# A change to a kernel

A Trainium2 kernel in raw Bass. Each change is traced through the code before it is run; then its result is given, and at the end why.

## The inputs

From the reference program:

~~~python
D_MODEL = 1024
BATCH = 1
SEQ = 256
DEPTH = 2
DEC_BATCH = 8
DEC_SEQ = 4
PAST_LEN = 2048
PAGE_SIZE = 128
N_EVEN = (DEPTH + 1) // 2
N_ODD = DEPTH // 2
CONV_W = 4
EPS = 1e-6
D_RNN = D_MODEL
LRU_BLOCKS = 8
LRU_BW = D_RNN // LRU_BLOCKS
LRU_C = 8.0
D_INNER = 2 * D_MODEL
SSD_HEADDIM = 64
SSD_HEADS = D_INNER // SSD_HEADDIM
SSD_GROUPS = 4
SSD_HPG = SSD_HEADS // SSD_GROUPS
SSD_STATE = 128
SSD_CONV_DIM = D_INNER + 2 * SSD_GROUPS * SSD_STATE
SSD_IN_DIM = D_INNER + SSD_CONV_DIM + SSD_HEADS
SSD_CHUNK = 128
N_MEM = 256
MEM_HEADS = 4
MEM_HD = D_MODEL // MEM_HEADS
D_FF = 2816
N_EXPERTS = 8
TOP_K = 2
D_FF_EXPERT = 3584
kernel_name = 'hybrid_rglru_ssd_memxattn_decode_step'
~~~

The reference program's inputs, by name, type and shape:

~~~text
x_prompt: float32 [1, 256, 1024]
x_sample: float32 [8, 4, 1024]
state_lru_h: float32 [1, 8, 1024]
state_lru_conv: float32 [1, 8, 3, 1024]
state_ssd: float32 [1, 8, 32, 64, 128]
state_ssd_conv: float32 [1, 8, 3, 3072]
cache_mem_k: float32 [2, 8, 256, 4, 256]
cache_mem_v: float32 [2, 8, 256, 4, 256]
mem_prompt: float32 [1, 256, 1024]
norm_mix: float32 [2, 1024]
norm_mem: float32 [2, 1024]
norm_memkv: float32 [2, 1024]
norm_ffn: float32 [2, 1024]
norm_final: float32 [1024]
lru_w_in: float32 [1, 1024, 2048]
lru_conv_w: float32 [1, 4, 1024]
lru_conv_b: float32 [1, 1024]
lru_w_a: float32 [1, 8, 128, 128]
lru_b_a: float32 [1, 1024]
lru_w_x: float32 [1, 8, 128, 128]
lru_b_x: float32 [1, 1024]
lru_lam: float32 [1, 1024]
lru_w_out: float32 [1, 1024, 1024]
ssd_w_in: float32 [1, 1024, 5152]
ssd_conv_w: float32 [1, 4, 3072]
ssd_conv_b: float32 [1, 3072]
ssd_dt_bias: float32 [1, 32]
ssd_a_log: float32 [1, 32]
ssd_d: float32 [1, 32]
ssd_norm_g: float32 [1, 2048]
ssd_w_out: float32 [1, 2048, 1024]
mem_w_q: float32 [2, 1024, 1024]
mem_w_k: float32 [2, 1024, 1024]
mem_w_v: float32 [2, 1024, 1024]
mem_w_o: float32 [2, 1024, 1024]
ffn_w1: float32 [1, 1024, 2816]
ffn_w3: float32 [1, 1024, 2816]
ffn_w2: float32 [1, 2816, 1024]
moe_router: float32 [1, 1024, 8]
moe_w1: float32 [1, 8, 1024, 3584]
moe_w3: float32 [1, 8, 1024, 3584]
moe_w2: float32 [1, 8, 3584, 1024]
~~~

## The kernel

This version passes the check below. Parts that the changes do not touch are left out, as marked.

~~~python
from contextlib import ExitStack
import concourse.bass as bass
from concourse import mybir
F32 = mybir.dt.float32
F32R = mybir.dt.float32r
I32 = mybir.dt.int32
ALU = mybir.AluOpType
ACT = mybir.ActivationFunctionType
AX = mybir.AxisListType
P = 128
D = 1024
KD = D // P
# ... lines 13 to 15 left out
NT = SEQ + NB * TS
TOK = [(0, 128), (128, 128), (256, 32)]
# ... lines 18 to 24 left out
GROUPS = 4
# ... lines 26 to 28 left out
KF = FF // P
NE = 8
ROWS_BLOCKS = 3 * NE + 3
FIRST_BLOCK = (1, NE + 2)
FE = 3584
KFE = FE // P
# ... lines 35 to 38 left out
RAW = 7
HL = 7
CPE = 3 * KFE
PRESPLIT = {3: (0, 1), 4: (2,), 5: (3, 4), 6: (5,)}
NPRE = sum(len(ps) for ps in PRESPLIT.values())
THIRD = (D + 2) // 3
# ... lines 45 to 66 left out
def plan():
# ... lines 68 to 74 left out
    first = memory(0)
# ... lines 76 to 144 left out
PLAN = plan()
# ... lines 146 to 154 left out
    at, free = [], {}
# ... lines 156 to 176 left out
NRING = len(RING)
# ... lines 178 to 180 left out
def build_program(nc, t):
    NEED = []
    for _, _, chunks in PLAN:
# ... lines 184 to 187 left out
    for g, (key, eng, _) in enumerate(PLAN):
# ... lines 189 to 197 left out
    ALL_FULL, ALL_FREED = len(PLAN), freed_n["dve"]
    LAST_OF = {BANK[g]: g for g in range(len(PLAN)) if PLAN[g][1]}
    with ExitStack() as ctx:
        def sem(name):
            return ctx.enter_context(nc.semaphore(name))
        base = -(-nc.sbuf_base // 64) * 64
        arena = nc.alloc_sbuf_tensor("arena", [P, (nc.sbuf_usable_end - base) // 4 - 64], F32)
        def at(name, shape, dtype, offset):
            return nc.alloc_sbuf_tensor_at(name, [P] + shape, dtype, offset=offset, align_bytes=4)
# ... lines 207 to 212 left out
        SLOT = KD * NT * 4
        S = [area + i * SLOT for i in range(11)]
        tail = S[10] + SLOT
# ... lines 216 to 222 left out
        def par(name):
            a, n = SMALL[name]
            return small[:, a:a + n]
        ident, tri, ones = par("ident"), par("tri"), par("ones")
        eps = par("eps")
# ... lines 228 to 335 left out
        unread = at("unread", [1], F32, S[2] + 8192 + 128)
# ... lines 337 to 342 left out
        x_tok = at("x_tok", [3, D], F32, S[1])
# ... lines 344 to 347 left out
        o_g = o_e + 3072 + 1152 + 8192
# ... lines 349 to 353 left out
        ye = at("ye", [D], F32, o_g + 8192 + KFE * 1024)
        y_rows = at("y_rows", [6, D], F32, o_g + 8192)
        o_r = o_g + 8192 + KFE * 1024 + 4096
        lg = at("lg", [3, NE], F32, o_r)
        cmp1 = at("cmp1", [3, NE, NE], F32, o_r + 128)
        cmp2 = at("cmp2", [3, NE, NE], F32, o_r + 896)
        rank = at("rank", [3, NE], F32, o_r + 1664)
        m1 = at("m1", [3, NE], F32, o_r + 1760)
        m2 = at("m2", [3, NE], F32, o_r + 1856)
        v12 = at("v12", [4, 3], F32, o_r + 1952)
        pos = at("pos", [3, NE], F32, o_r + 2048)
        row = at("row", [3, NE], F32, o_r + 2144)
        far = at("far", [2, 3, NE], F32, o_r + 2240)
        msk = at("msk", [3, NE], F32, o_r + 2432)
        own_row = at("own_row", [2, 3], F32, o_r + 2528)
        row_i = at("row_i", [2, 3], I32, o_r + 2592)
        g12 = at("g12", [2, 3], F32, o_r + 2656)
        ss = at("ss", [3], F32, o_r + 2720)
        rms = at("rms", [3], F32, o_r + 2752)
        inv = at("inv", [3], F32, o_r + 2784)
# ... lines 374 to 383 stand in the diff
        x_in = sem("x_in")
        mem_in = [sem(f"mem_in{i}") for i in range(2)]
        warm = sem("warm")
        prev_in = sem("prev_in")
# ... lines 388 to 396 left out
        full = sem("full")
# ... lines 398 to 425 left out
        yh_done = sem("yh_done")
        yl_done = sem("yl_done")
# ... lines 428 to 463 left out
        ysq_done = sem("ysq_done")
        msk_done = sem("msk_done")
        sel_done = sem("sel_done")
        xp_done = sem("xp_done")
# ... lines 468 to 473 stand in the diff
        row_done = sem("row_done")
        rows_out = sem("rows_out")
        rows_back = [sem(f"rows_back{m}") for m in range(3)]
        sum_done = sem("sum_done")
        ss_done = sem("ss_done")
        rms_done = sem("rms_done")
        class Pass:
            def __init__(self, c):
                def s(name):
                    return sem(f"{name}_{c}")
# ... lines 484 to 490 left out
                self.xl = s("e_xl")
# ... lines 492 to 495 left out
                self.gl = s("e_gl")
                self.ye = s("e_ye")
                self.y_out = s("e_y_out")
                self.y_free = s("e_y_free")
# ... lines 500 to 505 stand in the diff
        for j in range(KD):
            for c in range(-(-KF * j // 8) - (1 if KF * j % 8 else 0), -(-KF * (j + 1) // 8)):
                CHUNK_GROUP[NEED[KEY["f2", 0]] - -(-KF // 8) + c] = KEY["f2", j]
        for l in range(2):
# ... lines 510 to 570 left out
        def _(sp):
            sp.dma_start(memx_g[:, 0:MEM_HALF], t["mem"][:, 0:MEM_HALF]).then_inc(mem_in[0], 16)
            def keys_home(l):
                if l == 0:
                    sp.wait_ge(full, KEY["v", 1, 1, 1] + 1)
                    sp.wait_ge(y_done, KD)
                else:
                    sp.wait_ge(y_done, KD + GROUPS)
                    sp.wait_ge(full, KEY["state", 1, GROUPS - 1] + 1)
                first = NEED[KEY["s scores", l, 0]] - 2
                for k in range(first, first + HOMES):
                    sp.dma_start(landing_place(k), t["stream"][k, :, :]).then_inc(landing(k)[0], 16)
            for i in range(NSTAT):
                kind, n = PLACE[i]
                if TAKER[i] == KEY["xbc", SOON_AT]:
                    sp.wait_ge(full, KEY["f2", KD - 1] + 1)
# ... lines 587 to 593 left out
                if kind == "split":
                    sp.wait_ge(full, CHUNK_GROUP[CHUNK_OF[SPLIT_BEFORE[i]]] + 1)
                elif n >= RAW:
# ... lines 597 to 599 left out
                    else:
                        sp.wait_ge(full, TAKER[before] + 1)
# ... lines 602 to 627 left out
        def _(act):
# ... lines 629 to 669 left out
            def token_rows(first, last):
                for i in range(first, last):
                    rows, m, cols = TOK[i % 3][1], i % 3, i // 3 * 512
# ... lines 673 to 863 left out
            def gates(c0, n):
                for c in range(c0, c0 + n):
                    b = ready(("z", c), NT)
                    for i in range(SOON):
                        if 1152 * (c + 1) > 18432 - 4096 * (i + 1):
                            act.wait_ge(full, KEY["y off", i // 2] + 1)
# ... lines 870 to 872 left out
            act.activation(dec[:, :, :], dec[:, :, :], ACT.Exp).then_inc(dec_done, 1)
            act.activation(cdec[:, :], last_dec[:, :], ACT.Exp).then_inc(dec_done, 1)
            act.activation(dec4[:, :], dec4[:, :], ACT.Exp)
            act.activation(ea4[:, :], acs4[:, :], ACT.Exp)
            act.activation(mt4[:, :], mt4[:, :], ACT.Exp).then_inc(ex_done, 1)
            b = ready("s decay", NB * HEADS)
            act.wait_ge(silu_done, NXBC)
            act.activation(sdec[:, :], b, ACT.Exp).then_inc(act_freed, 1)
            gates(0, 1)
            b = ready(("bt", 2), P)
            act.activation(bt4[:, :], b, ACT.Copy).then_inc(act_freed, 1)
            act.wait_ge(zero_done, 3)
            act.activation(own(cm, GROUPS), by_sequence(bc[:, 4:8, SEQ:NT]), ACT.Copy).then_inc(sh_done, 1)
            gates(1, 3)
            def send(b):
                hi_upto(AHEAD[KEY["s state", b, GROUPS - 1]])
                for half in range(2):
                    k = 2 * (b % 2) + half
                    act.wait_ge(sn_done, 4 * b + 2 * half + 2)
                    act.dma_start(t["out_ssd_s"][b, half], s_new[k][:, :]).then_inc(state_out[k], 16)
# ... lines 893 to 897 left out
            for tt, (c0, n) in enumerate(TOK[:2]):
                b = ready(("bt", tt), rows=n)
                act.activation(bt[0:n, :], b, ACT.Copy).then_inc(act_freed, 1)
                def state_part(hb):
# ... lines 902 to 904 left out
                    act.activation(eb[:, :], b, ACT.Exp).then_inc(act_freed, 1)
# ... lines 906 to 909 left out
                for hb in range(8):
                    k = tt * 8 + hb
                    b = ready(("ab", tt, hb), 4 * n, n)
                    if k >= 4:
                        act.wait_ge(full, KEY["y", (k - 4) // 8, (k - 4) % 8] + 1)
# ... lines 915 to 922 left out
                if tt == 0:
                    for g in range(GROUPS):
                        b = ready(("state", 0, g))
                        act.activation(s_a[:, g * 512:(g + 1) * 512], b, ACT.Copy).then_inc(act_freed, 1)
# ... lines 927 to 929 left out
            act.activation(grt[:, :], b, ACT.Sqrt, bias=eps[:, 0:1], scale=GROUPS / DI).then_inc(act_freed, 1)
            for g in range(GROUPS):
                act.wait_ge(y_done, KD + g + 1)
                act.activation(y_hi[:, 4 * g:4 * g + 4, :], y[:, 4 * g:4 * g + 4, :], ACT.Copy) \
                    .then_inc(yh_done, 1)
# ... lines 935 to 945 left out
            def experts(c):
                s = PASSES[c]
                def hi(e, p):
                    slot = (NRING + p) % RAW
                    first = 16 * ((NRING + p) // RAW) if c == 0 else REST_USES + 16 * (p // RAW)
                    act.wait_ge(s.landed[slot], e * (16 * CPE // RAW) + first + 16)
                    act.wait_ge(s.used, e * CPE + p + 1)
                    act.activation(w_hi[:, (NSPLIT + p) % HL, :], raw[:, slot, :], ACT.Copy) \
                        .then_inc(s.hi, 1)
                nv = VIRTUAL[c][1]
                def rows_hi(done):
                    for half in range(2):
                        act.wait_ge(s.gather, done + half + 1)
                        act.activation(xe_hi[:, half * 512:half * 512 + 512], ps[:, half, :], ACT.Copy) \
# ... lines 960 to 965 stand in the diff
                    def ahead(n):
                        nonlocal done
                        while done < min(n, CPE):
                            hi(e, done)
                            done += 1
                    ahead(HL - 1)
                    act.wait_ge(s.used, e * CPE + HL)
                    act.wait_ge(s.y_free, e + 1)
                    act.activation(ye[:, :], ps[:, 5:7, :], ACT.Copy).then_inc(s.ye, 1)
                    for f in range(FB):
                        ahead(8 * f + 4 + HL - 1)
                        act.wait_ge(s.used, e * CPE + 8 * f + 4 + HL)
                        act.wait_ge(s.g, e * FB + f + 1)
                        act.activation(sil[:, f % 2, :], ps[:, f % 2, :], ACT.Silu).then_inc(s.silu, 1)
                        if f >= 1:
                            ahead(8 * f + 4 + HL)
                            act.wait_ge(s.turn, e * FB + f)
                            act.activation(gt_hi[:, 4 * f - 4:4 * f, :], ps[:, 4, :], ACT.Copy) \
                                .then_inc(s.gh, 1)
                    ahead(8 * FB + 2 + HL - 1)
                    act.wait_ge(s.turn, e * FB + FB)
                    act.activation(gt_hi[:, 4 * FB - 4:4 * FB, :], ps[:, 4, :], ACT.Copy).then_inc(s.gh, 1)
                    ahead(8 * FB + 16 + HL - 1)
                    rows_hi(2 * e + 2)
                    ahead(CPE)
                if c == 0:
# ... lines 992 to 1007 stand in the diff
                act.activation(rms[0:n, m:m + 1], ss[0:n, m:m + 1], ACT.Sqrt, bias=eps[0:n, 0:1], scale=1.0 / D) \
                    .then_inc(rms_done, 1)
            for m, (c0, n) in enumerate(TOK):
                act.wait_ge(fin_done, m + 1)
                act.dma_start(t["out_x"][c0:c0 + n, :], y_rows[0:n, 2 * m + 1, :]).then_inc(x_out, 16)
            act.wait_ge(x_out, 48)
        @block.vector
        def _(dve):
            ptr, steps = [0], [0]
            def lo_upto(n):
                while ptr[0] < min(n, NSPLIT):
# ... lines 1019 to 1021 left out
                    dve.tensor_tensor(w_lo[:, o % HL, :], landing_place(k),
                                      w_hi[:, o % HL, :].bitcast(F32), ALU.subtract).then_inc(lo_done, 1)
# ... lines 1024 to 1028 left out
            def ready(key, n=512, rows=P):
                g = KEY[key]
                lo_upto(behind(g))
                dve.wait_ge(full, g + 1)
# ... lines 1033 to 1036 left out
            def link(ins):
                steps[0] += 1
                ins.then_inc(chain, 1)
                dve.wait_ge(chain, steps[0])
            def lo_half(dst, src, hi, done):
                dve.tensor_tensor(dst, src, hi.bitcast(F32), ALU.subtract).then_inc(done, 1)
            def scaled_lo(lo, src, gain, hi, j, count):
                dve.wait_ge(hh_done, count)
                dve.scalar_tensor_tensor(lo[:, j, :], src[:, j, :], gain[:, j:j + 1], hi[:, j, :].bitcast(F32),
                                         ALU.mult, ALU.subtract).then_inc(hl_done, 1)
            def inverse(n):
                link(dve.reciprocal(rs[:, :], rt[:, :]))
                dve.engine_nop().then_inc(rs_done, 1)
            def low_rows(i):
                n, m, cols = TOK[i % 3][1], i % 3, i // 3 * 512
# ... lines 1052 to 1054 left out
            def residual(key, gain, count=None):
                for j in range(KD):
                    b = ready(key + (j,), NT)
                    dve.tensor_tensor(x[:, j, :], x[:, j, :], b, ALU.add).then_inc(dve_freed, 1)
                    if gain is not None and j:
                        scaled_lo(h_lo, x, gain, h_hi, j - 1, count + j)
                    if (key, j) == (("mem out", 1), 1):
                        lo_upto(NSPLIT)
                        dve.wait_ge(lo_done, NSPLIT)
                        dve.engine_nop().then_inc(PASSES[0].lo, RAW)
                    for p in PRESPLIT.get(j, ()) if key == ("mem out", 1) else ():
                        dve.wait_ge(PASSES[0].hi, p + 1)
                        dve.tensor_tensor(w_lo[:, (NSPLIT + p) % HL, :], raw[:, (NRING + p) % RAW, :],
                                          w_hi[:, (NSPLIT + p) % HL, :].bitcast(F32), ALU.subtract) \
                            .then_inc(PASSES[0].lo, 1)
# ... lines 1070 to 1076 left out
            def softplus(z, n, turn):
                dve.scalar_tensor_tensor(sp[:, 0, 0:n], z, -1.0, z, ALU.mult, ALU.max).then_inc(sp_abs, 1)
                dve.wait_ge(sp_exp, turn)
                dve.tensor_scalar(sp[:, 2, 0:n], sp[:, 1, 0:n], 1.0, None, ALU.add).then_inc(sp_sum, 1)
# ... lines 1081 to 1090 left out
            def conv_tile(out, src, tmp, w, done):
# ... lines 1092 to 1098 left out
                dve.scalar_tensor_tensor(out[:, SEQ:NT].rearrange("p (b w) -> p b w", w=TS),
                                         samples(src[:, PS0:PADW], TS + CW - 1, k, TS), w[:, k:k + 1],
                                         samples(tmp[:, PS0:PADW], TS + CW - 1, 0, TS),
                                         ALU.mult, ALU.add).then_inc(done, 1)
# ... lines 1103 to 1112 left out
            dve.engine_nop().then_inc(rs_done, 1)
            def key_tile(l, j, ahead=None):
                g = KEY["k", l, j]
                lo_upto(behind(g) if ahead is None else ahead)
                dve.wait_ge(full, g + 1)
# ... lines 1118 to 1382 left out
            for tt, (c0, n) in enumerate(TOK[:2]):
# ... lines 1384 to 1390 left out
                dve.engine_nop().then_inc(dve_freed, 1)
# ... lines 1392 to 1396 left out
                def mix(hb):
# ... lines 1398 to 1404 left out
                    if tt == 1:
                        act_read(("state ab", hb))
                        if hb:
                            dve.wait_ge(full, KEY["y", 1, hb - 1] + 1)
# ... lines 1409 to 1432 left out
            for g in range(GROUPS + 1):
                if g < GROUPS:
# ... lines 1435 to 1440 left out
                    dve.engine_nop().then_inc(dve_freed, 1)
                if g:
                    tiles = slice(4 * g - 4, 4 * g)
                    dve.wait_ge(yh_done, KD + g)
# ... lines 1445 to 1448 left out
            for g in range(GROUPS):
                b = ready(("state", 1, g))
                dve.tensor_tensor(s_b[:, g * 512:(g + 1) * 512], s_a[:, g * 512:(g + 1) * 512], b,
                                  ALU.add).then_inc(sb_done, 1)
                dve.engine_nop().then_inc(dve_freed, 1)
# ... lines 1454 to 1470 left out
            dve.engine_nop().then_inc(dve_freed, 1)
# ... lines 1472 to 1481 left out
            dve.tensor_tensor(msk[:, :, :], m1[:, :, :], m2[:, :, :], ALU.add).then_inc(msk_done, 1)
# ... lines 1483 to 1488 left out
            dve.tensor_tensor(xt_lo[:, :, 0:2], columns, xt_hi[:, :, 0:2].bitcast(F32), ALU.subtract) \
                .then_inc(sel_done, 1)
            low_rows(3)
            b = ready("pos", 3 * NE)
            link(dve.tensor_copy(pos[:, :, :].rearrange("p a m -> p (a m)"), b))
            dve.engine_nop().then_inc(dve_freed, 1)
            for m, (_, n) in enumerate(TOK):
                dve.scalar_tensor_tensor(sel0[0:n, m, :], par("iota")[0:n, :], pos[0:n, m, 0:1],
                                         msk[0:n, m, 0:1].broadcast_to([n, P]), ALU.is_equal, ALU.mult) \
                    .then_inc(sel_done, 1)
            for i in (4, 5):
                low_rows(i).then_inc(sel_done, 1)
# ... lines 1501 to 1512 stand in the diff
                off = first - (THIRD * third - 2)
                dve.wait_ge(full, ALL_FULL + third + 1)
                if third == 0:
# ... lines 1516 to 1521 stand in the diff
                dve.tensor_scalar(far[:, 0, :, :], pos[:, :, :], P - 0.5, float(NE * P), ALU.is_gt, ALU.mult)
                link(dve.tensor_scalar(far[:, 1, :, :], pos[:, :, :], 2 * P - 0.5, float((NE - 1) * P),
                                       ALU.is_gt, ALU.mult))
                link(dve.tensor_tensor(row[:, :, :], row[:, :, :], far[:, 0, :, :], ALU.add))
                link(dve.tensor_tensor(row[:, :, :], row[:, :, :], far[:, 1, :, :], ALU.add))
                dve.tensor_tensor(far[:, 0, :, :], m1[:, :, :], row[:, :, :], ALU.mult)
                link(dve.tensor_tensor(far[:, 1, :, :], m2[:, :, :], row[:, :, :], ALU.mult))
                link(dve.tensor_reduce(own_row[:, :, :], far[:, :, :, :], AX.X, ALU.add))
                dve.tensor_copy(row_i[:, :, :], own_row[:, :, :]).then_inc(row_done, 1)
                dve.tensor_copy(cmax_i[:, :], cmax[:, :]).then_inc(cnt_done, 1)
            def normed_rows(m):
                n = TOK[m][1]
                dve.scalar_tensor_tensor(htok[0:n, m, :], x_tok[0:n, m, :], rs_tok[0:n, m:m + 1], g_ffn_row[0:n, :],
                                         ALU.mult, ALU.mult).then_inc(dve_freed, 1)
            def gate_weights():
# ... lines 1537 to 1543 stand in the diff
                def lo(e, p):
                    dve.wait_ge(s.hi, e * CPE + p + 1)
                    dve.tensor_tensor(w_lo[:, (NSPLIT + p) % HL, :], raw[:, (NRING + p) % RAW, :],
                                      w_hi[:, (NSPLIT + p) % HL, :].bitcast(F32), ALU.subtract) \
                        .then_inc(s.lo, 1)
                v0, nv = VIRTUAL[c]
                if c:
                    dve.engine_nop().then_inc(s.lo, RAW)
                dve.engine_nop().then_inc(s.g, 2)
                dve.engine_nop().then_inc(s.gl, 1)
                dve.engine_nop().then_inc(s.y_free, 1)
                def rows_lo(done):
                    for half in range(2):
                        cols = slice(half * 512, half * 512 + 512)
                        dve.wait_ge(s.xh, done + half + 1)
                        lo_half(xe_lo[:, cols], ps[:, half, :], xe_hi[:, cols], s.xl)
                rows_lo(0)
                def expert(e, done, between=()):
                    def ahead(n):
                        nonlocal done
                        while done < min(n, CPE):
                            lo(e, done)
                            done += 1
                    def turned(f):
                        dve.wait_ge(s.gh, e * FB + f + 1)
                        lo_half(gt_lo[:, 4 * f:4 * f + 4, :], ps[:, 4, :].rearrange("p (a m) -> p a m", a=4),
                                gt_hi[:, 4 * f:4 * f + 4, :], s.gl)
                    for other in between:
                        ahead(done + 1)
                        other()
                    for f in range(FB):
                        if f >= 1:
                            ahead(8 * f + 4 + HL - 1)
                            turned(f - 1)
                        ahead(8 * f + 8 + HL - 1)
                        dve.wait_ge(s.used, e * CPE + 8 * f + 8 + HL)
                        dve.wait_ge(s.silu, e * FB + f + 1)
                        dve.tensor_tensor(ge[:, f % 2, :], sil[:, f % 2, :], ps[:, 2 + f % 2, :], ALU.mult) \
                            .then_inc(s.g, 1)
                    ahead(8 * FB + 2 + HL - 1)
                    turned(FB - 1)
                    ahead(8 * FB + 16 + HL - 1)
                    rows_lo(2 * e + 2)
# ... lines 1587 to 1608 stand in the diff
                link(dve.reciprocal(inv[0:n, m:m + 1], rms[0:n, m:m + 1]))
                dve.scalar_tensor_tensor(y_rows[0:n, 2 * m + 1, :], x_tok[0:n, m, :], inv[0:n, m:m + 1],
                                         g_row[0:n, :], ALU.mult, ALU.mult).then_inc(fin_done, 1)
        @block.tensor
        def _(pe):
            opened, used = [0], [0]
            def claim(key, n=512, rows=P):
# ... lines 1616 to 1626 left out
            def close(ins):
                ins.then_inc(full, 1)
# ... lines 1629 to 1796 left out
            def rows_of_x(first, last):
                for i in range(first, last):
                    c0, n = TOK[i % 3]
# ... lines 1800 to 1810 left out
            first = NEED[KEY["f2", 0]] - -(-KF // 8)
# ... lines 1812 to 1857 left out
            def token_major(tt):
                c0, n = TOK[tt]
# ... lines 1860 to 1919 left out
            for tt, (c0, n) in enumerate(TOK[:2]):
# ... lines 1921 to 1950 left out
                for hb in range(10):
# ... lines 1952 to 1962 left out
                    if tt == 1:
                        if hb == 0:
                            pe.wait_ge(act_freed, FREED[KEY["state", 0, GROUPS - 1]][1])
# ... lines 1966 to 1992 left out
            for g in range(GROUPS):
                pe.wait_ge(yl_done, KD + g + 1)
                for j in range(2):
                    for k in range(4 * g, 4 * g + 4):
                        hi, lo = weights(k0 + 2 * j + k // 8)
                        cols = slice(k % 8 * P, (k % 8 + 1) * P)
# ... lines 1999 to 2020 left out
            def keep_clock(out, times):
                pe.wait_ge(PASSES[0].lo, RAW + 1)
# ... lines 2023 to 2040 left out
            def experts(c):
                s = PASSES[c]
                def rows_of(first, last):
                    for j in range(first, last):
                        a = pe.transpose(ps[:, j // 4, (j % 4) * P:(j % 4 + 1) * P], xs[:, j * P:(j + 1) * P], ident)
                    if last % 4 == 0:
                        a.then_inc(s.gather, 1)
                def gather(e):
                    pe.wait_ge(s.rows, 16 * e + 16 * c)
                    rows_of(0, 4)
# ... lines 2051 to 2058 stand in the diff
                    for third in range(3):
                        settled(5 + third)
                        cols = slice(THIRD * third, THIRD * (third + 1))
                        for m, (_, n) in enumerate(TOK):
                            if third == 0:
                                pe.wait_ge(sel_done, m + 2)
                            elif m:
                                pe.wait_ge(sel_done, m + 4)
                            a = pe.matmul(ps[:, 5 + third, 0:THIRD], sel0[0:n, m, :], xt_hi[0:n, m, cols],
                                          start=(m == 0), stop=False)
                            if third == 0 and m == 0:
                                a.then_inc(s.used, HL)
                            a = pe.matmul(ps[:, 5 + third, 0:THIRD], sel0[0:n, m, :], xt_lo[0:n, m, cols],
                                          start=False, stop=(m == 2))
                        a.then_inc(full, 1)
# ... lines 2074 to 2077 left out
                    pe.wait_ge(dve_freed, ALL_FREED + 2)
                    rows_of(2, 4)
                    rows_of(4, 5)
                    pe.wait_ge(dve_freed, ALL_FREED + 3)
# ... lines 2082 to 2087 stand in the diff
                        for c4 in range(4):
                            p = 8 * f + 4 * which + c4
                            k = (NSPLIT + p) % HL
                            if p in (0, 2):
                                pe.wait_ge(s.xl, 2 * e + p // 2 + 1)
                            pe.wait_ge(s.lo, e * CPE + p + 1 + RAW)
                            for kk in range(2):
                                ka, w = 2 * c4 + kk, slice(kk * 512, (kk + 1) * 512)
                                a = mm3(out, xe_hi[:, ka * P:(ka + 1) * P], xe_lo[:, ka * P:(ka + 1) * P],
                                        w_hi[:, k, w], w_lo[:, k, w], ka == 0, ka == KD - 1)
                            a.then_inc(s.used, 1)
# ... lines 2099 to 2110 left out
                    pe.wait_ge(s.ye, e + 1)
                    for kt_ in range(KFE):
# ... lines 2113 to 2119 left out
                        pe.wait_ge(s.lo, e * CPE + p + 1 + RAW)
                        for nb in range(2):
                            w = slice(nb * 512, (nb + 1) * 512)
                            a = mm3(ps[:, 5 + nb, :], gt_hi[:, kt_, :], gt_lo[:, kt_, :], w_hi[:, k, w], w_lo[:, k, w],
                                    kt_ == 0, kt_ == KFE - 1)
# ... lines 2125 to 2135 stand in the diff
            def add_squares(i, sq):
                n = sq.shape[-1]
                for j in range(1, KD):
                    pool.wait_ge(sq_done, KD * (i + 1) + j + 1)
# ... lines 2140 to 2146 left out
            pool.wait_ge(full, KEY["mem norm"] + 1)
# ... lines 2148 to 2176 left out
            def zero_attention(l):
                pool.wait_ge(full, KEY["norm", 3 * l + 1] + 1)
                pool.memset(qm[:, :], 0.0).then_inc(zero_done, 1)
                pool.wait_ge(full, KEY["q", l, KD - 1] + 1)
                pool.memset(pm[:, :, :], 0.0).then_inc(zero_done, 1)
            pool.wait_ge(y_done, KD)
            pool.wait_ge(full, KEY["v", 1, 1, 1] + 1)
# ... lines 2184 to 2189 left out
            pool.wait_ge(full, KEY["mem out", 0, KD - 1] + 1)
# ... lines 2191 to 2213 left out
            pool.wait_ge(full, KEY["dt"] + 1)
# ... lines 2215 to 2219 left out
            def decayed(b):
                for half in range(2):
# ... lines 2222 to 2225 left out
                    pool.tensor_tensor(s_new[k][:, :].rearrange("p (h f) -> p h f", f=64),
                                       landing_place(i).rearrange("p (h f) -> p h f", f=64),
                                       sdec[:, b * HEADS + 16 * half:b * HEADS + 16 * half + 16]
                                       .unsqueeze(2).broadcast_to([P, 16, 64]), ALU.mult).then_inc(sn_dec, 1)
            for b in range(NB):
                decayed(b)
            for tt, (_, n) in enumerate(TOK[:2]):
                pool.wait_ge(xt_done, 4 * (tt + 1))
                pool.wait_ge(dec_done, 1)
                if tt:
                    pool.wait_ge(full, KEY["state", tt - 1, GROUPS - 1] + 1)
# ... lines 2237 to 2240 left out
                if tt == 1:
                    pool.wait_ge(dec_done, 2)
                    pool.wait_ge(full, KEY["y", 1, 7] + 1)
# ... lines 2244 to 2247 left out
            pool.wait_ge(sb_done, GROUPS)
# ... lines 2249 to 2253 left out
            pool.wait_ge(full, KEY["ssd out", KD - 1] + 1)
# ... lines 2255 to 2260 left out
            pool.wait_ge(row_done, 1)
            for m, (_, n) in enumerate(TOK):
                pool.wait_ge(dve_freed, ALL_FREED + 3 + m + 1)
                for k in range(2):
                    pool.indirect_dma_start(x_rows, bass.IndirectOffsetOnAxis(row_i[0:n, k, m:m + 1], 0),
                                            htok[0:n, m, :], None).then_inc(rows_out, 16)
            pool.wait_ge(rows_out, 96)
            def experts(c):
                s = PASSES[c]
# ... lines 2270 to 2275 stand in the diff
                    after = t["x_rows"][bass.ds(e + (first + 1), 1), :, :].rearrange("a p n -> p (a n)")
                    pool.dma_start(xs[:, :], after).then_inc(s.rows, 16)
                    pool.wait_ge(s.ye, e + 1)
                    before = t["y_rows"][bass.ds(e + (first - 1), 1), :, :].rearrange("a p n -> p (a n)")
# ... lines 2280 to 2303 stand in the diff
    s = np.zeros((P, NSMALL), np.float32)
    def put(name, v):
        at, n = SMALL[name]
        v = np.asarray(v)
# ... lines 2308 to 2351 left out
def stream_inputs(np, a):
# ... lines 2353 to 2356 left out
    def flat(w):
        w = columns(w)
        n, _, k = w.shape
        w = w.reshape(n, P, k // P, P).transpose(0, 2, 1, 3).reshape(-1, 8, P, P)
        return w.transpose(0, 2, 1, 3).reshape(-1, P, CH)
    def rows(w):
# ... lines 2363 to 2373 left out
    parts = memory(0) + [columns(a["lru_w_in"][0])]
# ... lines 2375 to 2442 left out
~~~

## The check

Each version is built for the chip and then run in the instruction-level simulator with its race detector on. The run must end, and the outputs must be finite and agree with the reference within bounds. A version can fail by a data race, a semaphore race, a deadlock, NaN or inf, wrong values, a read of memory that it has not written, or a refusal by the build. The simulator fills memory that was never written with NaN and refuses most reads of bytes that still belong to an earlier tile. The race detector takes semaphore waits and drains, with what follows from them, as order. Queue order serves between TensorE's matmuls and transposes, except in the row-tile case below; on another engine it does not order a compute instruction's write after an earlier compute instruction's read, whatever the distance. It also counts as data races, when nothing orders them, two engines on one PSUM bank and 32-partition quadrant, reads included; two matmuls from different row tiles of one tiling mode into one bank and quadrant; and two Pool instructions in which different Q7 cores both read or both write the same 16 partitions, the cores being counted from each operand's start partition. A wait on an engine's compute instruction covers its earlier compute instructions. Most reads of SBUF or PSUM bytes last written under another tensor's name are refused, padding included.

## Change 1, to the kernel above

~~~diff
--- before.py
+++ after.py
@@ -374,10 +374,24 @@
         rms_tok = at("rms_tok", [3], F32, o_r + 2816)
         rs_tok = at("rs_tok", [3], F32, o_r + 2848)
         sel0 = at("sel0", [3, P], F32R, o_g)
+        sel7 = at("sel7", [3, P], F32, o_g + 4096)
+        sel_t = at("sel_t", [NT], F32R, tail)
+        ye_hi = at("ye_hi", [D], F32R, o_g)
+        ye_lo = at("ye_lo", [D], F32R, o_g + 4096)
+        made_0 = at("made_0", [3, D], F32, S[3])
+        made_1 = at("made_1", [2, D], F32, S[0])
+        made_2 = at("made_2", [D], F32, S[3] + 69632)
+        made = [[made_0[:, m, :] for m in range(3)], [made_1[:, 0, :], made_1[:, 1, :], made_2[:, :]]]
+        known = [at(f"known{i}", [2, 3], F32, o_r + 3104 + 32 * i) for i in range(2)]
+        g_part = [at(f"g_part{i}", [2, 3], F32, o_r + 3168 + 32 * i) for i in range(2)]
+        row_f = [at(f"row_f{i}", [2, 3], F32, o_r + 3232 + 32 * i) for i in range(2)]
+        row_part = [at(f"row_part{i}", [2, 3], I32, o_r + 3296 + 32 * i) for i in range(2)]
+        g7_parts = at("g7_parts", [2, 3], F32, o_r + 3360)
+        g7 = at("g7", [3], F32, o_r + 3392)
         rs_slot = at("rs_slot", [1], F32, o_r + 2880)
         cmax = at("cmax", [1], F32, o_r + 3008)
         cmax_i = at("cmax_i", [1], I32, o_r + 3072)
-        assert o_r + 3104 <= S[3] + 69632 and S[3] + 69632 + 4 * D <= tail
+        assert o_r + 3424 <= S[3] + 69632 and S[3] + 69632 + 4 * D <= tail
         assert S[2] + 7168 >= S[1] + 16 * D
         ps = ctx.enter_context(nc.psum_tensor("ps", [P, 8, 512], F32))
         small_in = sem("small_in")
@@ -468,6 +482,7 @@
         xpe_done = sem("xpe_done")
         cnt_done = sem("cnt_done")
         fin_done = sem("fin_done")
+        x_tok_done = sem("x_tok_done")
         zeros_set = sem("zeros_set")
         rows_zero = sem("rows_zero")
         g_in = sem("g_in")
@@ -500,6 +515,10 @@
         PASSES = [Pass(c) for c in range(2)]
         REST_USES = 16 * sum(place == ("split", 0) for place in PLACE)
         VIRTUAL = [(0, NE), (NE, 2 * NE)]
+        LAST_EARLY, FIRST_LATE = NE * P - 0.5, FIRST_BLOCK[1] * P - 0.5
+        Y_DONE = KD + GROUPS
+        HALVES = [(0, 0), (1, 0), (0, 1), (1, 1), (2, 0), (2, 1)]
+        HALF_BANK = {(0, 0): 0, (0, 1): 1, (1, 0): 2, (1, 1): 3, (2, 0): 4, (2, 1): 7}
         block = ctx.enter_context(nc.Block())
         STATE_CHUNK = [NEED[KEY["y off", i // 2]] - 2 + i % 2 for i in range(2 * NB)]
         CHUNK_GROUP = list(TAKER)
@@ -960,6 +979,8 @@
                             .then_inc(s.xh, 1)
                 rows_hi(0)
                 if c == 0:
+                    act.wait_ge(full, ALL_FULL + 4)
+                    act.activation(sel_t[:, :], ps[:, 4, 0:NT], ACT.Copy).then_inc(x_tok_done, 1)
                     act.wait_ge(xp_done, 1)
                     act.activation(v12[:, 3, :], v12[:, 2, :], ACT.Exp).then_inc(xpe_done, 1)
                 def expert(e, done):
@@ -992,16 +1013,23 @@
                     expert(0, NPRE)
                 with act.Fori(1 - c, nv) as e:
                     expert(e, 0)
-                act.wait_ge(s.used, nv * CPE + HL)
-                act.wait_ge(s.y_free, nv + 1)
-                act.activation(ye[:, :], ps[:, 5:7, :], ACT.Copy).then_inc(s.ye, 1)
+                if c:
+                    act.wait_ge(s.used, nv * CPE + HL)
+                    act.wait_ge(s.y_free, nv + 1)
+                    act.activation(ye[:, :], ps[:, 5:7, :], ACT.Copy).then_inc(s.ye, 1)
             experts(0)
             over = overflow(act)
+            act.activation(unread[:, :], eps[:, 0:1], ACT.Sqrt)
+            act.wait_ge(PASSES[0].used, NE * CPE + HL)
+            for half in range(2):
+                act.activation(ye_hi[:, half * 512:half * 512 + 512], ps[:, 5 + half, :], ACT.Copy) \
+                    .then_inc(yh_done, 1)
             with act.If(over > P):
                 experts(1)
+                act.wait_ge(sum_done, 12)
                 act.nop()
             for m, (c0, n) in enumerate(TOK):
-                act.wait_ge(sum_done, m + 1)
+                act.wait_ge(sum_done, (4, 4, 6)[m])
                 act.activation(y_rows[0:n, 2 * m, :], x_tok[0:n, m, :], ACT.Square,
                                accum_out=ss[0:n, m:m + 1]).then_inc(ss_done, 1)
                 act.wait_ge(ss_done, m + 1)
@@ -1501,12 +1529,10 @@
             b = ready("cnt", NE)
             link(dve.tensor_reduce(cmax[:, :], b, AX.X, ALU.max))
             dve.engine_nop().then_inc(dve_freed, 1)
-            dve.tensor_tensor(cmp1[:, :, 0, :], m1[:, :, :], lg[:, :, :], ALU.mult)
-            link(dve.tensor_tensor(cmp1[:, :, 1, :], m2[:, :, :], lg[:, :, :], ALU.mult))
-            dve.tensor_reduce(v12[:, 0, :], cmp1[:, :, 0, :], AX.X, ALU.add)
-            link(dve.tensor_reduce(v12[:, 1, :], cmp1[:, :, 1, :], AX.X, ALU.add))
-            link(dve.tensor_tensor(v12[:, 2, :], v12[:, 1, :], v12[:, 0, :], ALU.subtract))
-            dve.tensor_tensor(v12[:, 2, :], v12[:, 2, :], rs_tok[:, :], ALU.mult).then_inc(xp_done, 1)
+            for m, (_, n) in enumerate(TOK):
+                dve.scalar_tensor_tensor(sel7[0:n, m, :], par("iota")[0:n, :], pos[0:n, m, NE - 1:NE],
+                                         msk[0:n, m, NE - 1:NE].broadcast_to([n, P]), ALU.is_equal, ALU.mult) \
+                    .then_inc(sel_done, 1)
             dve.wait_ge(g_in, 32)
             for third in range(3):
                 first, last = max(0, THIRD * third - 2), THIRD * (third + 1) - 2
@@ -1516,6 +1542,13 @@
                     link(dve.tensor_copy(rs_slot[:, :], ps[:, 5, 0:1]))
                 dve.scalar_tensor_tensor(xs[:, first:last], ps[:, 5 + third, off:THIRD], rs_slot[:, 0:1],
                                          g_ffn_row[:, first:last], ALU.mult, ALU.mult).then_inc(dve_freed, 1)
+            def two_logits():
+                dve.tensor_tensor(cmp1[:, :, 0, :], m1[:, :, :], lg[:, :, :], ALU.mult)
+                link(dve.tensor_tensor(cmp1[:, :, 1, :], m2[:, :, :], lg[:, :, :], ALU.mult))
+                dve.tensor_reduce(v12[:, 0, :], cmp1[:, :, 0, :], AX.X, ALU.add)
+                link(dve.tensor_reduce(v12[:, 1, :], cmp1[:, :, 1, :], AX.X, ALU.add))
+                link(dve.tensor_tensor(v12[:, 2, :], v12[:, 1, :], v12[:, 0, :], ALU.subtract))
+                dve.tensor_tensor(v12[:, 2, :], v12[:, 2, :], rs_tok[:, :], ALU.mult).then_inc(xp_done, 1)
             def own_rows():
                 dve.tensor_tensor(row[:, :, :], pos[:, :, :], par("ebase").unsqueeze(1).broadcast_to([P, 3, NE]),
                                   ALU.add)
@@ -1537,7 +1570,28 @@
                 dve.wait_ge(xpe_done, 1)
                 link(dve.tensor_scalar(v12[:, 0, :], v12[:, 3, :], 1.0, None, ALU.add))
                 link(dve.reciprocal(g12[:, 0, :], v12[:, 0, :]))
-                dve.tensor_tensor(g12[:, 1, :], g12[:, 0, :], v12[:, 3, :], ALU.mult)
+                link(dve.tensor_tensor(g12[:, 1, :], g12[:, 0, :], v12[:, 3, :], ALU.mult))
+            def parts():
+                dve.tensor_tensor(g7_parts[:, 0, :], m1[:, :, NE - 1], g12[:, 0, :], ALU.mult)
+                link(dve.tensor_tensor(g7_parts[:, 1, :], m2[:, :, NE - 1], g12[:, 1, :], ALU.mult))
+                dve.tensor_tensor(g7[:, :], g7_parts[:, 0, :], g7_parts[:, 1, :], ALU.add)
+                dve.tensor_scalar(known[0][:, :, :], own_row[:, :, :], LAST_EARLY, None, ALU.is_lt)
+                link(dve.tensor_scalar(known[1][:, :, :], own_row[:, :, :], FIRST_LATE, None, ALU.is_gt))
+                for i in range(2):
+                    dve.tensor_tensor(g_part[i][:, :, :], g12[:, :, :], known[i][:, :, :], ALU.mult)
+                    link(dve.scalar_tensor_tensor(row_f[i][:, :, :], own_row[:, :, :], 1.0 - 2 * P, known[i][:, :, :],
+                                                  ALU.add, ALU.mult))
+                    dve.tensor_scalar(row_part[i][:, :, :], row_f[i][:, :, :], 2.0 * P - 1, None, ALU.add) \
+                        .then_inc(row_done, 1)
+            def add_rows(i, done):
+                for m, (_, n) in enumerate(TOK):
+                    dve.wait_ge(rows_back[m], 32 * (i + 1))
+                    for k in range(2):
+                        a = dve.scalar_tensor_tensor(x_tok[0:n, m, :], made[k][m][0:n, :], g_part[i][0:n, k, m:m + 1],
+                                                     x_tok[0:n, m, :], ALU.mult, ALU.add)
+                        link(a)
+                        if done:
+                            dve.engine_nop().then_inc(sum_done, 1)
             def experts(c):
                 s = PASSES[c]
                 links = [0]
@@ -1587,22 +1641,26 @@
                     ahead(CPE)
                 if c == 0:
                     dve.wait_ge(act_freed, FREED[KEY["ht", 5]][1])
-                    expert(0, NPRE, [own_rows] + [lambda m=m: normed_rows(m) for m in range(3)] + [gate_weights])
+                    expert(0, NPRE, [two_logits, own_rows] + [lambda m=m: normed_rows(m) for m in range(3)]
+                           + [gate_weights, parts])
                 with dve.Fori(1 - c, nv) as e:
                     expert(e, 0)
             experts(0)
             over = overflow(dve)
+            add_rows(0, False)
+            for half in range(2):
+                cols = slice(half * 512, half * 512 + 512)
+                dve.wait_ge(yh_done, Y_DONE + half + 1)
+                lo_half(ye_lo[:, cols], ps[:, 5 + half, :], ye_hi[:, cols], yl_done)
+            for i, (m, half) in enumerate(HALVES):
+                n, cols = TOK[m][1], slice(half * 512, half * 512 + 512)
+                dve.wait_ge(full, ALL_FULL + 4 + i + 1)
+                dve.scalar_tensor_tensor(x_tok[0:n, m, cols], ps[0:n, HALF_BANK[m, half], :], g7[0:n, m:m + 1],
+                                         x_tok[0:n, m, cols], ALU.mult, ALU.add).then_inc(sum_done, 1)
             with dve.If(over > P):
                 experts(1)
+                add_rows(1, True)
                 dve.nop()
-            for m, (_, n) in enumerate(TOK):
-                dve.wait_ge(rows_back[m], 32)
-                for k in range(2):
-                    a = dve.scalar_tensor_tensor(x_tok[0:n, m, :], y_rows[0:n, 2 * m + k, :], g12[0:n, k, m:m + 1],
-                                                 x_tok[0:n, m, :], ALU.mult, ALU.add)
-                    if k == 0:
-                        link(a)
-                a.then_inc(sum_done, 1)
             dve.wait_ge(g_in, 32)
             for m, (_, n) in enumerate(TOK):
                 dve.wait_ge(rms_done, m + 1)
@@ -2051,8 +2109,7 @@
                     rows_of(4, 8)
                 nv = VIRTUAL[c][1]
                 if c:
-                    pe.wait_ge(PASSES[0].ye, VIRTUAL[0][1] + 1)
-                    pe.wait_ge(PASSES[0].xl, 2 * (VIRTUAL[0][1] + 1))
+                    pe.wait_ge(sum_done, 6)
                     pe.matmul(ps[:, 5, 0:P], ident, ident, start=True, stop=True).then_inc(s.used, HL)
                     gather(0)
                 else:
@@ -2082,6 +2139,10 @@
                     rows_of(5, 8)
                     for b in (2, 3, 4):
                         settled(b)
+                    pe.wait_ge(sel_done, 9)
+                    for m, (c0, n) in enumerate(TOK):
+                        a = pe.transpose(ps[:, 4, c0:c0 + n], sel7[0:n, m, :], ident[0:n, 0:n])
+                    a.then_inc(full, 1)
                 with pe.Fori(0, nv) as e:
                     def up(f, which):
                         out = ps[:, 2 * which + f % 2, :]
@@ -2125,11 +2186,19 @@
                         a.then_inc(s.used, 1)
             experts(0)
             over = overflow(pe)
+            pe.wait_ge(x_tok_done, 1)
+            pe.wait_ge(PASSES[0].xl, 2 * (VIRTUAL[0][1] + 1))
+            for m, half in HALVES:
+                c0, n = TOK[m]
+                cols = slice(half * 512, half * 512 + 512)
+                pe.wait_ge(yl_done, Y_DONE + half + 1)
+                out = ps[0:n, HALF_BANK[m, half], :]
+                pe.matmul(out, sel_t[:, c0:c0 + n], ye_hi[:, cols], start=True, stop=False)
+                pe.matmul(out, sel_t[:, c0:c0 + n], ye_lo[:, cols], start=False, stop=True).then_inc(full, 1)
             with pe.If(over > P):
                 experts(1)
                 pe.wait_ge(PASSES[1].xl, 2 * (VIRTUAL[1][1] + 1))
                 pe.nop()
-            pe.wait_ge(PASSES[0].xl, 2 * (VIRTUAL[0][1] + 1))
             pe.nop()
         @block.gpsimd
         def _(pool):
@@ -2270,6 +2339,7 @@
                 nv, first = VIRTUAL[c][1], FIRST_BLOCK[c]
                 if c:
                     pool.wait_ge(PASSES[0].gather, 2 * (VIRTUAL[0][1] + 1))
+                    pool.wait_ge(sum_done, 6)
                     pool.dma_start(xs[:, :], t["x_rows"][first, :, :]).then_inc(s.rows, 16)
                 with pool.Fori(0, nv) as e:
                     pool.wait_ge(s.gather, 2 * e + 2)
@@ -2280,24 +2350,25 @@
                     pool.dma_start(before, ye[:, :]).then_inc(s.y_out, 16)
                     pool.wait_ge(s.y_out, 16 * e + 16)
                     pool.sem_inc(s.y_free, 1)
-                pool.wait_ge(s.ye, nv + 1)
-                pool.dma_start(t["y_rows"][first + nv - 1, :, :], ye[:, :]).then_inc(s.y_out, 16)
-                pool.wait_ge(s.y_out, 16 * (nv + 1))
-            def bring_back(blocks):
-                made = t["y_rows"][0:blocks, :, :].rearrange("v p d -> (v p) d")
+                if c:
+                    pool.wait_ge(s.ye, nv + 1)
+                    pool.dma_start(t["y_rows"][first + nv - 1, :, :], ye[:, :]).then_inc(s.y_out, 16)
+                    pool.wait_ge(s.y_out, 16 * (nv + 1))
+            def bring_back(i, blocks):
+                rows = t["y_rows"][0:blocks, :, :].rearrange("v p d -> (v p) d")
                 for m, (_, n) in enumerate(TOK):
                     for k in range(2):
-                        pool.indirect_dma_start(y_rows[0:n, 2 * m + k, :], None, made,
-                                                bass.IndirectOffsetOnAxis(row_i[0:n, k, m:m + 1], 0)) \
+                        pool.indirect_dma_start(made[k][m][0:n, :], None, rows,
+                                                bass.IndirectOffsetOnAxis(row_part[i][0:n, k, m:m + 1], 0)) \
                             .then_inc(rows_back[m], 16)
             experts(0)
+            pool.wait_ge(row_done, 3)
+            bring_back(0, NE)
             over = overflow(pool)
             with pool.If(over > P):
                 experts(1)
-                bring_back(ROWS_BLOCKS - 1)
-                pool.nop()
-            with pool.Else():
-                bring_back(FIRST_BLOCK[1] - 1)
+                pool.wait_ge(sum_done, 6)
+                bring_back(1, ROWS_BLOCKS - 1)
                 pool.nop()
             pool.nop()
 def small_inputs(np, a):
~~~

### Trace

1. Inventory, in diff order.
 - Tensors: sel7, sel_t, ye_hi/ye_lo at `o_g`, made_0/1/2, and small parts from `o_r + 3104` to 3424.
 - Semaphore `x_tok_done`, and constants HALVES and HALF_BANK (banks 0, 1, 2, 3, 4, 7).
 - ACT: after `rows_hi(0)`, a copy of bank 4 to sel_t precedes the `xp_done` wait. The last ye copy is kept only for c = 1. ye_hi is made from banks 5 and 6, and the sum_done thresholds change.
 - DVE: the logit block leaves its early place and becomes `two_logits`; three sel7 builds take its place. `parts` and `add_rows` are added.
 - DVE: the between list becomes `[two_logits, own_rows] + ... + [gate_weights, parts]`. Half updates of x_tok follow the pass.
 - PE: sel7 transposes into bank 4, twelve closing matmuls, and new waits.
 - Pool: last-block store only for c = 1, `bring_back(i, blocks)` through row_part, and waits on row_done and sum_done.

2. Space. SLOT = 8 * 288 * 4 = 9216, so `tail` = S[3] + 8 * 9216 = S[3] + 73728. made_2 spans S[3] + 69632 for 4096 bytes and ends exactly at `tail`. The small tensors are 24 bytes on 32-byte spacing: known 3104/3136, g_part 3168/3200, row_f 3232/3264, row_part 3296/3328, g7_parts 3360, g7 3392 to 3404. None overlaps another, and cmax_i ends at 3076. The previous occupants of S[0], S[3] and `tail` are in left-out lines.

3. sel7. Rows 0:n are written by DVE for m = 0, 1, 2, each incrementing sel_done. Is the threshold 9 right? The xt_lo step printed gives 1, the sel0 builds give 3, `low_rows(4)` and `low_rows(5)` give 2: total 6. Adding three gives 9. PE's `wait_ge(sel_done, 9)` covers all three builds, and each transpose reads only rows 0:n. The count agrees.

4. Bank 4. PE transposes write 128 + 128 + 32 = 288 columns, inside one bank, float32 in and out. `full` stands at ALL_FULL + 3 after the thirds and reaches ALL_FULL + 4, the value ACT waits for. The six closing halves then give ALL_FULL + 5 to + 10, matching `ALL_FULL + 4 + i + 1` for i = 0..5. These values close.

5. sel7 and sel0 lie in the 8192 bytes before y_rows. ye_hi is written only after `PASSES[0].used` reaches NE * CPE + HL, so every expert matmul has completed. ye_lo waits for yh_done. PE's reads of them wait for yl_done at Y_DONE + half + 1. Closing matmuls into banks 0 and 1 follow `xl` at 18, which is 2 from `rows_lo(0)` plus 8 * 2. The Trainium skill's PSUM page requires guarding per bank and quadrant; these waits guard banks 0 and 1, and banks 5 and 6 are not written by this block.

6. Index arithmetic of `parts`. With P = 128, row_f = (own_row - 255) * known, then 255 is added: a known row keeps its number and an unknown one becomes 255, with g_part 0. LAST_EARLY = 1023.5 matches 8 gathered blocks. row_done becomes 1 from own_rows and 3 after parts; Pool waits for 1, then 3. Nothing wrong here.

7. The moved logits. ACT in `experts(0)` runs, in queue order: `rows_hi(0)`; `wait_ge(full, ALL_FULL + 4)`; the sel_t copy; `wait_ge(xp_done, 1)`; the Exp into v12[:, 3]; and only then the call `expert(0, NPRE)`. Who now increments xp_done? The only printed increment is the last line of `two_logits` on DVE. Previously that line ran before the thirds, so ACT's wait was met early.

8. When does DVE reach `two_logits`? After `rows_lo(0)` and the FREED wait, `expert(0, NPRE, [two_logits, ...])` runs
 `for other in between: ahead(done + 1); other()`.
 NPRE = 2 + 1 + 2 + 1 = 6, so done starts at 6. The first trip calls `ahead(7)`: 6 < min(7, 84) holds, so `lo(0, 6)` is issued first. Its first line is `dve.wait_ge(s.hi, e * CPE + p + 1)`, that is s.hi >= 7. Only afterwards comes `two_logits`.

9. Who brings s.hi to 7? The presplit part covers p = 0..5: DVE's own printed presplit waits are `PASSES[0].hi, p + 1`, so s.hi has no offset and is 6 after p = 5. Could ACT have issued p = 6 ahead of the xp_done wait? ACT's `expert` starts with done = NPRE = 6, so p = 6 belongs to it. There `ahead(HL - 1)` is `ahead(6)` and issues nothing. The first `hi(0, 6)` comes in the f = 0 trip through `ahead(10)`. That lies behind `act.wait_ge(xp_done, 1)` in ACT's queue.

10. Can anything release either side? ACT stands at xp_done >= 1, which needs `two_logits`. DVE stands at s.hi >= 7, which needs `hi(0, 6)` after ACT's wait. The Trainium skill's page on PSUM says ScalarE and VectorE queues are strict FIFO, so neither passes its own wait. PE cannot help: its `s.used` increment by HL = 7 would satisfy `hi(0, 6)` (used >= 7), but that instruction is never reached. PE itself stops once it needs s.lo for p = 6: `wait_ge(s.lo, 6 + 1 + RAW)` = 14, while s.lo is RAW + 6 = 13. Pool waits on row_done, since own_rows comes after two_logits. The cycle is closed.

11. Check against the old order: own_rows was the first entry, with the same `ahead(7)`. Then xp_done was already 1, ACT could take Exp and enter expert, and s.hi reached 7. So the same `ahead` was harmless there, and the move creates the cycle. It is in the unconditional part of pass 0 and does not depend on overflow or data.

12. Remaining places. With k = 0 and k = 1 both linked in `add_rows`, the x_tok updates are ordered. sum_done is 6 after the halves, and 12 after `add_rows(1, True)`, matching ACT's wait of 12. These matter only beyond the stop.

13. Forecast: the ACT/DVE cycle over xp_done and s.hi is met on every schedule before the first expert's seventh weight piece is used. No certain earlier fault stands in the printed lines. The run is expected to stop with engines waiting on each other.

Verdict before the run: it deadlocks (chance of passing: 3 in 100).

### Result

The version deadlocked.

~~~text
DeadlockException: Deadlock detected!
simulate(): machine quiescent with 30 timeline(s) still parked — deadlock:
  core 0 I-15592: parked on SemWait { wait: SyncWait { sync_type: semaphore, id: 225, ant_name: Some("e_lo_0"), wait_mode: sem_ge_reg, wait_value: None, wait_reg: Some("PE_tmp_15589") }, receive_overhead_ns: 29 }
  core 0 I-17747: parked on SemWait { wait: SyncWait { sync_type: semaphore, id: 216, ant_name: Some("row_done"), wait_mode: sem_ge_imm, wait_value: Some(1), wait_reg: None }, receive_overhead_ns: 8 }
  core 0 I-17927: parked on SemWait { wait: SyncWait { sync_type: semaphore, id: 225, ant_name: Some("e_lo_0"), wait_mode: sem_ge_reg, wait_value: None, wait_reg: Some("SP_tmp_940") }, receive_overhead_ns: 0 }
  core 0 I-4108: parked on SemWait { wait: SyncWait { sync_type: semaphore, id: 208, ant_name: Some("xp_done"), wait_mode: sem_ge_imm, wait_value: Some(1), wait_reg: None }, receive_overhead_ns: 8 }
[cut]
~~~

## Trying a fix

Steps 7 to 10 found it: `xp_done` >= 1 is ScalarE's wait, `row_done` >= 1 Pool's; both `e_lo_0` waits starve behind the same stop. The message is cut before any `s.hi` line. `two_logits` must precede `ahead(7)`; calling it directly before `expert` keeps it after the thirds.

~~~diff
--- before.py
+++ after.py
@@ -1642,5 +1642,6 @@
                 if c == 0:
                     dve.wait_ge(act_freed, FREED[KEY["ht", 5]][1])
-                    expert(0, NPRE, [two_logits, own_rows] + [lambda m=m: normed_rows(m) for m in range(3)]
+                    two_logits()
+                    expert(0, NPRE, [own_rows] + [lambda m=m: normed_rows(m) for m in range(3)]
                            + [gate_weights, parts])
                 with dve.Fori(1 - c, nv) as e:
~~~

`xp_done` now rises before any wait for piece 6, so ScalarE reaches `hi(0, 6)` and VectorE can go on to `own_rows`. Six callbacks remain and carry `done` from 6 to 12, below the 14 asked for in the first `f` trip, so they add no new cycle. The main risk is a fault hidden so far: the new tensors over left-out occupants of `S[0]`, `S[3]` and `tail`, or an order missing in the closing part. Chance of passing: 77 in 100.

The patched version deadlocked.

~~~text
DeadlockException: Deadlock detected!
simulate(): machine quiescent with 10 timeline(s) still parked — deadlock:
  Core 0: DVE waits for an instruction of its own.
  The program has branches, so an instruction said to be still to come may never run.
  Core 0: DVE is stuck at I-8700 (TensorScalarPtr, kernel.py:1669): chain (Sem137) is 179 and must be >= 185. DVE I-8702 (Reciprocal, kernel.py:1668) would add 1, but comes 1 instruction after this wait, on the same engine; 1 more instruction would add to it.
  Core 0: PL is stuck at I-17911 (EventSemaphore): barrier_Pool_Activation_PE_DVE_SP_gather (Sem96) is 2 and must be >= 4. ACT I-17902 (Drain, just after kernel.py:1040) would add 1, but comes 4 instructions after I-5469, where ACT is stuck; 1 more instruction would add to it.
[cut]
~~~

### A second try, on top of the first

The first fault is gone: VectorE has passed `two_logits` and reached the closing norm. Hidden behind it was a static count. The stuck instruction is VectorE's `scalar_tensor_tensor` after the first closing `reciprocal`: `chain` is 179 and must be 185. `link` counts in Python while the program is built, and `add_rows(1, True)` under `dve.If(over > P)` calls it 3 * 2 = 6 times. With the branch not taken, 178 + 1 = 179 arrives and 178 + 6 + 1 = 185 is awaited. ScalarE and the barrier likely follow; the message is cut. A repair can keep `chain` independent of the branch. `sum_done` has no waiter after the branch above 6, so it can order the six updates inside it. The other printed branch bodies of VectorE call no `link`.

~~~diff
--- before.py
+++ after.py
@@ -1590,7 +1590,9 @@
                         a = dve.scalar_tensor_tensor(x_tok[0:n, m, :], made[k][m][0:n, :], g_part[i][0:n, k, m:m + 1],
                                                      x_tok[0:n, m, :], ALU.mult, ALU.add)
-                        link(a)
                         if done:
-                            dve.engine_nop().then_inc(sum_done, 1)
+                            a.then_inc(sum_done, 1)
+                            dve.wait_ge(sum_done, 6 + 2 * m + k + 1)
+                        else:
+                            link(a)
             def experts(c):
                 s = PASSES[c]
~~~

`link` is no longer counted inside the branch, so the closing wait asks for 179 on either path. In the branch `sum_done` runs from 7 to 12, each update waited for before the next, and ScalarE's wait for 12 still closes. The closing section after the branch is little tried yet: a wrong value or a missing order there, or an overlap with left-out tensors, could still show. Reaching the last norm with no race reported weighs in favour. Chance of passing: 85 in 100.

The patched version passed the check.

The pass confirms both cures in the simulator (not run on a chip). The skipped branch now leaves `chain` whole. The second run's 179 shows the branch not taken, so the new `sum_done` waits inside it are likely unexercised. The first patch takes `two_logits` out of the interleaved list. The first try said that it must precede `ahead(7)`, which is too strict: ScalarE's `xp_done` wait and Exp could instead move behind the `ahead(10)` of its first `f` trip, which issues `hi(0, 6)`. Behind its first `ahead` they would not help, since `ahead(6)` issues nothing. The second gives up nothing.

## Why change 1 failed

No wait can be met by an increment that itself depends on passing that wait. This follows from the code, with the strict FIFO queues that the Trainium skill's PSUM page gives ScalarE and VectorE, so a chip would hang too. Before the change the logits stood ahead of the thirds, outside the interleaved list.

The second fault has its own rule: where a wait after a runtime branch uses a count kept while the program is built, that count must match what either path adds at run time. Before the change the row updates, with their `link` calls, stood after the `If`, so they ran on either path.

The trace in hindsight. The forecast was right for the first stop, and steps 7 to 10 decided it. Step 9 infers that `s.hi` is 6 from VectorE's waits; ScalarE's presplit lines are left out.

Step 12 matched the `sum_done` thresholds but passed over the second hang: it did not ask what `link` counts in `add_rows(1, True)` when the branch is skipped. The second run showed it. The pass of the patched version also settles, for the path that ran, the doubt of step 2 about the earlier occupants of `S[0]`, `S[3]` and `tail`. The path with `over > P` is likely still open.

To carry over. When a producer is moved into work interleaved with a software pipeline, list the waits issued before it on its engine and check that none needs an instruction that stands behind a wait for that producer. When a helper with a build-time step count moves inside a runtime `If`, check the later waits with the branch skipped.
